# A change to a kernel

A Trainium2 kernel in raw Bass. Each change is traced through the code before it is run; then its result is given, and at the end why.

## The inputs

From the reference program:

~~~python
D_MODEL = 1024
BATCH = 1
SEQ = 512
DEPTH = 1
SSM_HEADDIM = 64
SSM_HEADS = 16
SSM_INNER = SSM_HEADS * SSM_HEADDIM
SSM_GROUPS = 2
SSM_HPG = SSM_HEADS // SSM_GROUPS
SSM_STATE = 64
CONV_K = 4
CHUNK = 128
CONV_DIM = SSM_INNER + 2 * SSM_GROUPS * SSM_STATE
ATT_HEADS = 8
ATT_HEADDIM = 128
ATT_INNER = ATT_HEADS * ATT_HEADDIM
Q_BLOCK = 128
N_BRANCHES = 2
EPS = 1e-6
IN_SPLITS = (SSM_INNER, CONV_DIM, SSM_HEADS, ATT_INNER, ATT_INNER, ATT_INNER, ATT_INNER, ATT_HEADS, N_BRANCHES * D_MODEL)
IN_COLS = int(sum(IN_SPLITS))
DEPTH_2 = 2
N_A = DEPTH_2 // 2
N_B = DEPTH_2 - N_A
N_HEADS = 16
HEAD_DIM = D_MODEL // N_HEADS
CONV_W = 31
FFN_DIM = 2816
FFN_CONV_W = 3
PLE_DIM = 256
LN_EPS = 1e-5
DN_ALPHA = (2.0 * DEPTH_2) ** 0.25
DN_BETA = (8.0 * DEPTH_2) ** -0.25
_drawn_inputs = setup_inputs
def setup_inputs(seed=0):
    out = dict(first_inputs(seed))
    for name, value in second_inputs(seed + 1).items():
        if name != "x":
            out[name + "_2"] = value
    return out
def setup_inputs(seed=0):
    import zlib
    import numpy as np
    out = dict(_drawn_inputs(seed))
    spreads = {}
    factors = {'b_ada': 8.0,
     'norm_w': 4.372,
     'conv_b': 25.32,
     'd_skip': 200.0,
     'ssm_norm_w': 6.897,
     'b_gate': 29.973,
     'a_pw1_b_2': 8.0,
     'a_dw_b_2': 6.556,
     'a_ln_g_2': 75.281,
     'a_ln_b_2': 70.806,
     'a_pw2_b_2': 24.338,
     'ffn_conv_b_2': 8.0}
    for name, (base, spread) in spreads.items():
        noise = np.random.default_rng([zlib.crc32(name.encode()), seed]).standard_normal(out[name].shape)
        drawn = base * np.exp(spread * noise) if base else spread * noise
        out[name] = __import__('jax').numpy.asarray(drawn.astype(out[name].dtype))
    for name, factor in factors.items():
        out[name] = (out[name] * factor).astype(out[name].dtype)
    return out
~~~

## The kernel

This version passes the check below. Parts that the changes do not touch are left out, as marked.

~~~python
from contextlib import ExitStack
import numpy as np
import concourse.bass as bass
from concourse import mybir
F32 = mybir.dt.float32
F32R = mybir.dt.float32r
BF16 = mybir.dt.bfloat16
ACT = mybir.ActivationFunctionType
ALU = mybir.AluOpType
AX_X = mybir.AxisListType.X
P = 128
D = 1024
T = 512
KC = D // P
NT = T // P
SSM_HEADS, SSM_P, SSM_N, SSM_GROUPS = 16, 64, 64, 2
# ... lines 17 to 22 left out
SB_HEADS, SB_DIM = 16, 64
DW_K = 31
PAD = DW_K - 1
TAPS, QUADS = 4, 4
PE_TAPS = TAPS * QUADS
LAST_TAPS = PE_TAPS + TAPS
HSW = T + TAPS * QUADS
# ... lines 30 to 50 left out
V_BANKS = (4, 0)
# ... lines 52 to 107 left out
def build(nc, w, w_ada, w_gate, c_row, w_small, w_ple, p_t, x_t, par, out):
    with ExitStack() as ctx:
# ... lines 110 to 116 left out
        H = at("H", 16, [P, KC, T], F32R)
# ... lines 118 to 121 left out
        A = 96
# ... lines 123 to 163 left out
        KS = at("KS", A + 0, [P, SB_HEADS, T], F32R)
# ... lines 165 to 218 left out
        TRIR = small("TRIR", [P, P + 1], F32R)
# ... lines 220 to 224 left out
        PS = ctx.enter_context(nc.psum_tensor("PS", [P, 8, T], F32))
# ... lines 226 to 245 left out
        slot_done = sem("slot_done")
        tok_done = sem("tok_done")
        bank_free = sem("bank_free")
# ... lines 249 to 270 left out
        hs_in = [sem("hs_in0"), sem("hs_in1"), sem("hs_in2")]
# ... lines 272 to 329 left out
        def _(pool):
# ... lines 331 to 391 left out
            def first_lo(m):
                pool.wait_ge(hi_ready, m + 1)
                nc.gpsimd.tensor_tensor(L[:, m, :], XN[:, m, :], H[:, m, :].bitcast(F32), ALU.subtract).then_inc(h_ready, 1)
# ... lines 395 to 407 left out
            for n, (base, cm) in enumerate(((0, 1), (TAPS - 1, -1))):
                pool.wait_ge(i32_ready, n + 1)
                nc.gpsimd.affine_select(out=I32[:], in_=I32[:], compare_op=ALU.is_ge, fill=0.0, base=base,
                                        pattern=[[-TAPS * cm, 32]], channel_multiplier=cm).then_inc(i32_ready, 1)
            ln_lo("w_out", L, X, H)
# ... lines 413 to 422 left out
            for stage in ("pw2", "down0", "wo"):
                ln_lo(stage, L, X, H)
# ... lines 425 to 433 left out
        def _(sp):
# ... lines 435 to 456 left out
            def stack(m):
# ... lines 458 to 460 left out
                for g in range(4):
                    rows_g = HC[32 * g:32 * g + 32, m, 0:HSW]
                    shifted = bass.AP(rows_g.tensor, rows_g.offset, [list(rows_g.ap[0]), [1, TAPS], [1, HSW]])
                    sp.dma_start(HS[:, m % 3, g, :], shifted).then_inc(hs_in[m % 3], 16)
# ... lines 465 to 476 left out
        def _(pe):
            own = None
            def product(ps, wh, wl, xh, xl, start, stop, skip=False):
                nc.tensor.matmul(ps, wh, xh, start=start, stop=False, skip_group_check=skip)
                nc.tensor.matmul(ps, wh, xl, start=False, stop=False, skip_group_check=skip)
                return nc.tensor.matmul(ps, wl, xh, start=False, stop=stop, skip_group_check=skip)
# ... lines 483 to 516 left out
            hl, ylh = (H, L), (YH, YL)
            def normed(n):
                return h_ready, lambda k: KC * n + k + 1
            def token_major(stage, before_last=lambda: None):
                kp = KC // V_S
                for j in range(COUNT[stage]):
# ... lines 523 to 529 left out
                    for c in range(NT):
                        cc = slice(c * P, (c + 1) * P)
                        ps = PS[:, V_BANKS[g] + c, :]
                        for kk in range(kp):
                            k = kp * part + kk
                            wh, wl = WH[:, p, NT * kk:NT * kk + NT, :], WL[:, p, NT * kk:NT * kk + NT, :]
                            nc.tensor.matmul(ps, H[:, k, cc], wh, start=k == 0, stop=False)
                            nc.tensor.matmul(ps, H[:, k, cc], wl, start=False, stop=False)
                            mm = nc.tensor.matmul(ps, L[:, k, cc], wh, start=False, stop=k == KC - 1)
# ... lines 539 to 609 left out
            for k in range(KC):
                pe.wait_ge(h_ready, k + 1)
                for j in range(2):
                    if k == 0:
                        pe.wait_ge(w_lo, j + 1)
                    for u in range(2):
                        i = u * KC + k
                        mm = product(PS[:, 2 * j + u, :], WH[:, j, i, :], WL[:, j, i, :], H[:, k, :], L[:, k, :], k == 0,
# ... lines 618 to 621 left out
            for k in range(KC):
                mm = product(PS[0:SMALL, 4, :], SWH[:, k, :], SWL[:, k, :], H[:, k, :], L[:, k, :], k == 0, k == KC - 1)
# ... lines 624 to 630 left out
            def running_sums():
                ones = ONEC.to_broadcast([P, P])
                ps = PS[:, 6, 0:24 * NT].rearrange("p (c h) -> p c h", c=NT)
                total = PS[:, 6, 24 * NT:24 * NT + SSM_HEADS * NT].rearrange("p (c h) -> p c h", c=NT)
                pe.wait_ge(da_ready, 1)
                nc.tensor.matmul(ps, TRIU[:], DA[:], start=True, stop=True, skip_group_check=True)
                for n in range(1, NT):
                    nc.tensor.matmul(ps[:, n:NT, SSM_HEADS:24], ones, DA[:, 0:NT - n, SSM_HEADS:24], start=False,
                                     stop=True, skip_group_check=True)
                nc.tensor.matmul(total, ones, DA[:, :, 0:SSM_HEADS], start=False, stop=True,
                                 skip_group_check=True).then_inc(cs_ps, 1)
# ... lines 642 to 723 left out
            def seg(h):
# ... lines 725 to 728 left out
                ps = PS[:, 6 + h % 2, :]
                nc.tensor.matmul(ps, SEL[:, h:h + 1].to_broadcast([P, P]), CSX[:], start=True, stop=False)
                nc.tensor.matmul(ps, IDB[:], M_SSM[:].unsqueeze(1).to_broadcast([P, NT, P]), start=False,
                                 stop=True).then_inc(seg_ps, 1)
            def y(i):
# ... lines 734 to 740 left out
                for c in range(NT):
                    cc = slice(c * P, (c + 1) * P)
                    for u in range(2):
                        h = 2 * i + u
                        mm = nc.tensor.matmul(PS[u * 64:u * 64 + 64, 4 + i % 2, cc], XD[:, c, h * 64:h * 64 + 64],
                                              MT[:, h % 4, cc], start=c == 0, stop=True, skip_group_check=True)
                    for u in range(2 if c else 0):
                        mm = nc.tensor.matmul(PS[u * 64:u * 64 + 64, 4 + i % 2, cc],
                                              ST[g * 64:g * 64 + 64, c - 1, (r + u) * 64:(r + u) * 64 + 64],
                                              CE[g * 64:g * 64 + 64, r + u, cc], start=False, stop=True,
                                              skip_group_check=True)
                mm.then_inc(y_ps, 1)
            seg(0)
            seg(1)
            for i in range(KC):
                for u in range(2):
                    slot_step(2 * KC + 2 * i + u, "q", (hl, hl))
                    if i + 1 < KC:
                        seg(2 * i + 2 + u)
                y(i)
            gemm("z", (hl, hl))
            for j in range(COUNT["k"]):
                slot(Step(j), "k", (hl, hl))
                if j == 0:
                    norm()
            gemm("ssm_out", ((YHS, YL), hl), normed(N_SSM))
            token_major("v")
            def logits(i):
                h, qb = divmod(i, NT)
                n = (qb + 1) * P
                if i < 2:
                    pe.wait_ge(bank_free, GROUP0["v"] + 1)
                else:
                    pe.wait_ge(p_exp, i - 1)
                ps = PS[:, 4 + i % 2, :]
                nc.tensor.matmul(ps[:, qb * P:n], IDB[:], M_FOX[:], start=True, stop=False, skip_group_check=True)
                nc.tensor.matmul(ps[:, 0:n], QK[:, h, qb * P:n], QK[:, KC + h, 0:n], start=False, stop=False,
                                 skip_group_check=True)
                nc.tensor.matmul(ps[:, 0:n], SEL[:, 32 + h:33 + h].to_broadcast([P, P]), CSX[:, 0:n], start=False,
                                 stop=True, skip_group_check=True).then_inc(lg_ready, 1)
            def turn(i):
                h, qb = divmod(i, NT)
                pe.wait_ge(pn_ready, i + 1)
                if i:
                    pe.wait_ge(pt_ready, i)
                for kc in range(qb + 1):
                    mm = nc.tensor.transpose(PS[:, 6, kc * P:(kc + 1) * P], TT[:, i % 4, kc * P:(kc + 1) * P], IDENT[:])
                mm.then_inc(tr_ready, 1)
            def values(h):
                pe.wait_ge(pt_ready, NT * (h + 1))
                if h:
                    pe.wait_ge(ot_ready, h)
                for kc in range(NT):
                    mm = nc.tensor.matmul(PS[:, 7, kc * P:T], VTOK_F[:, kc, h * P:(h + 1) * P], PT[:, kc, kc * P:T],
                                          start=kc == 0, stop=True, skip_group_check=True)
                mm.then_inc(pv_done, 1)
            def att_out_first(u, k, x):
                g, b = SLOT0["att_out"], GROUP0["att_out"] % 2
                if (u, k) == (1, 0):
                    pe.wait_ge(w_lo, g + 1)
                    pe.wait_ge(bank_free, GROUP0["att_out"] - 1)
                i = u * KC + k
                return product(PS[:, 2 * b + u, :], WH[:, g % 2, i, :], WL[:, g % 2, i, :], x[0][:, k, :], x[1][:, k, :],
                               k == 0, k == KC - 1)
            n = NT * FOX_HEADS
            for i in range(n + 3):
                if i < n:
                    logits(i)
                    slot_step(i, "za", (hl, hl))
                else:
                    for k in ((0, 1), (2, 3), (4,))[i - n]:
                        mm = att_out_first(1, k, hl)
                if i >= 3 and (i - 3) % NT == NT - 1:
                    values((i - 3) // NT)
                if 2 <= i < n + 2:
                    turn(i - 2)
            for u, k in [(0, k) for k in range(6)] + [(1, k) for k in range(5, KC)] + [(0, k) for k in range(6, KC)]:
                if u == 0:
                    pe.wait_ge(ya_lo, k + 1)
                mm = att_out_first(u, k, hl if u else (YH, YLA))
            mm.then_inc(slot_done, 1)
# ... lines 822 to 836 stand in the diff
                    for g in range(4):
                        r = slice(32 * g, 32 * g + 32)
                        mm = nc.tensor.matmul(PS[r, tap_bank(m), :], DG[:, p, q, r],
                                              HS[:, m % 3, g, TAPS * q:TAPS * q + T], start=q == 0, stop=q == quads - 1,
                                              skip_group_check=True)
                mm.then_inc(cp_ps, 1)
            first_slot("pw1", "w_out", (hl, hl), True)
            for m in range(1, KC):
                slot(Step(m), "pw1", (hl, hl))
                if m == 2:
                    pe.wait_ge(cv_ready, 1)
                    nc.tensor.matmul(M0, CHUNKC.to_broadcast([P, P]), CV[:, 0, :], start=True,
                                     stop=True).then_inc(cm_ps, 1)
                if m < KC - 2:
                    taps(m - 1)
            for m in range(KC - 3, KC):
                taps(m)
            pe.wait_ge(cv_sum, KC - 2)
            pe.wait_ge(cv_sq_sum, KC - 2)
            for h in range(2):
                nc.tensor.matmul(PS[:, 4 + h, :], MEANC.to_broadcast([P, P]), ACCV[:, h].rearrange("p a t -> p (a t)"),
                                 start=True, stop=False, skip_group_check=True)
            for h in range(2):
                pe.wait_ge(cv_ready, KC + h)
                nc.tensor.matmul(PS[:, 4 + h, 0:HT], MEANC.to_broadcast([P, P]), CV[:, KC - 1, cols(h)], start=False,
                                 stop=True, skip_group_check=True)
                pe.wait_ge(st_acc, 2 * LN_AFTER["conv"] + h + 1)
                nc.tensor.matmul(PS[:, 4 + h, HT:T], MEANC.to_broadcast([P, P]), SQV[:, (KC - 1) % 2, cols(h)], start=False,
                                 stop=True, skip_group_check=True).then_inc(lst_ps, 1)
            mixed("pw2", (ylh, ylh), after="conv")
            def feed_forward(layer, mix):
                gate = f"gate{layer}"
                def ple(j):
                    if j == 1:
                        pe.wait_ge(bank_free, GROUP0[gate])
                    if j >= 2:
                        pe.wait_ge(pg_used, KC // 2 * layer + j - 1)
                    for u in range(2):
                        m = 2 * j + u
                        for k in range(PC):
                            mm = product(PS[:, ple_bank(layer, j) + u, :], WPH[:, k, m * P:(m + 1) * P],
                                         WPL[:, k, m * P:(m + 1) * P], PPH[:, k, :], PPL[:, k, :], k == 0, k == PC - 1)
                    mm.then_inc(pg_ready, 1)
                pe.wait_ge(ple_lo, layer + 1)
                ple(0)
                ple(1)
                ln_stats(mix, 1)
                ple(2)
                ple(3)
                first_slot(gate, mix, (hl, hl), False)
                for j in range(1, COUNT[gate]):
                    if j == 1:
                        pe.wait_ge(pg_used, KC // 2 * (layer + 1))
                    slot(Step(j), gate, (hl, hl))
                gemm(f"up{layer}", (hl, hl))
                down = f"down{layer}"
                for j in range(COUNT[down] // DOWN_S):
                    for part in range(DOWN_S):
                        pe.wait_ge(ff_lo, FC * layer + min(KC * (part + 1), FC))
                        if j == 3 and part == DOWN_S - 1:
                            last_slot(down, ((FH, FL), (FH, FL)))
                        else:
                            slot(Step(j), down, ((FH, FL), (FH, FL)), mul=DOWN_S, part=part, ks=min(KC, FC - part * KC),
                                 last=part == DOWN_S - 1 - (j == 3),
                                 midway=(lambda: ln_shift(down)) if j == 1 and part == 0 else None)
            feed_forward(0, "pw2")
            first_slot("q1", "down0", (hl, hl), True)
            for j in range(1, COUNT["q1"]):
                slot(Step(j), "q1", (hl, hl))
            gemm("k1", (hl, hl))
            def zs(h):
                pb, c = (h % 2) * 64, h // 2
                r = slice(pb, pb + 64)
                if h == 0:
# ... lines 911 to 916 stand in the diff
                order = (0, 1, 3, 2)
                reg = {kc: flat[:, SB_OFF[kc]:SB_OFF[kc] + T - kc * P] for kc in order}
                for kc in order:
                    nc.tensor.matmul(reg[kc], KS[:, h, kc * P:(kc + 1) * P], QHH[:, h, kc * P:T], start=kc != 3,
                                     stop=True, skip_group_check=True)
                for kc in order:
                    nc.tensor.matmul(reg[kc], KS[r, h, kc * P:(kc + 1) * P], QL[r, c, kc * P:T], start=False,
                                     stop=True, skip_group_check=True)
                for kc in order:
                    mm = nc.tensor.matmul(reg[kc][:, 0:P], IDB[:], M_SB[:], start=False, stop=True,
                                          skip_group_check=True)
                mm.then_inc(sz_ps, 1)
            token_major("v1", lambda: zs(0))
            def tri(h):
                if h == 0:
                    pe.wait_ge(tri_ready, 1)
                flat = sb_bank(h)
                for ex, ready in ((EXH[h % 2] if h else EXHS, sp_hi), (EXL[h % 2], sp_lo)):
                    pe.wait_ge(ready, 2 * h + 1)
                    for kc in (1, 2, 3, 0):
                        if kc == 0:
                            pe.wait_ge(ready, 2 * h + 2)
                        for jc in range(kc, NT):
                            o = SB_OFF[kc] + (jc - kc) * P
                            w = T - jc * P
                            lhs = TRIR[:, 0:P] if kc == jc else TRIR[:, P:P + 1].to_broadcast([P, P])
                            mm = nc.tensor.matmul(flat[:, o:o + w], lhs, ex[:, SB_OFF[jc]:SB_OFF[jc] + w],
                                                  start=False, stop=True, skip_group_check=True)
                mm.then_inc(tri_done, 1)
            def sb_values(h, kcs):
                if kcs[0] == 0:
                    pe.wait_ge(a_ready, h + 2)
                    if h >= 2:
                        pe.wait_ge(so_lo, h)
                for kc in kcs:
                    for u in range(2):
                        mm = nc.tensor.matmul(PS[u * 64:u * 64 + 64, 4 * u + 3, kc * P:T],
                                              VTOK[:, kc, (h + u) * 64:(h + u) * 64 + 64],
                                              AW[AW_OF[h + u]][:, SB_OFF[kc]:SB_OFF[kc] + T - kc * P], start=kc == 0,
                                              stop=True, skip_group_check=True)
                if kcs[-1] == NT - 1:
                    mm.then_inc(sb_pv, 1)
            for i in range(SB_HEADS + 2):
                if 1 <= i < SB_HEADS:
                    zs(i)
                if 1 <= i <= SB_HEADS:
                    tri(i - 1)
                if i >= 3 and i % 2:
                    sb_values(i - 3, (0,))
                if i >= 4 and i % 2 == 0:
                    sb_values(i - 4, (1, 2, 3))
            sb_values(SB_HEADS - 2, (1, 2, 3))
            mixed("wo", ((SYH, SYL), (SYH, SYL)), (so_lo, lambda k: max(2 * k + 2, SB_HEADS - 1)))
            feed_forward(1, "wo")
            ln_stats("down1", 1)
        @block.scalar
        def _(act):
            own = Chain(act, act_own)
            a = nc.scalar.activation
            tables = nc.scalar.preload_act_table_set
            def split_hi(s, mul, g):
                if isinstance(s.val(), int) and s.val(mul, g) >= NSLOTS:
                    return
                p = s.odd(mul, g)
                act.wait_ge(raw_in[p], 16 * s.half(mul, g) + 16)
                if not (isinstance(s.val(), int) and s.val(mul, g) < 2):
                    act.wait_ge(slot_done, s.val(mul, g - 1))
                a(WH[:, p], RAW[:, p], ACT.Copy).then_inc(w_hi, 1)
            def slots(stage, body, per=0, tail=0, head=0, split_first=True):
                g0 = SLOT0[stage]
                def one(s):
                    if split_first or not (isinstance(s.val(), int) and s.val() == 0):
                        split_hi(s, 1, g0 + 1)
                    body(s, s.odd(1, GROUP0[stage]))
                steps(act, own, COUNT[stage], per, one, tail=tail, head=head)
            def evacuated(s, stage):
                act.wait_ge(slot_done, s.val(1, SLOT0[stage] + 1))
            def squares(src, ready):
                tables("sqrt_and_others")
                for p in range(NP):
# ... lines 997 to 1034 left out
            for m in range(KC):
# ... lines 1036 to 1040 left out
                a(H[:, m, :], XN[:, m, :], ACT.Identity, bias=ADAV[:, m:m + 1], scale=GX[:, m:m + 1])
# ... lines 1042 to 1165 left out
            def half_hi(g, half):
# ... lines 1167 to 1173 left out
                elif g == SLOT0["att_out"] + 1:
# ... lines 1175 to 1225 left out
            def rms_hi(stage, h, p):
                act.wait_ge(lt_ready, 2 * NP * LN_AFTER[stage] + NP * h + p + 1)
                a(pair(H, p, cols(h)), pair(X, p, cols(h)), ACT.Copy).then_inc(lhi_ready, 1)
# ... lines 1229 to 1310 left out
            def ln_out(stage, h, p, g, b):
# ... lines 1312 to 1315 left out
                a(pair(H, p, cols(h)), pair(X, p, cols(h)), ACT.Copy).then_inc(lhi_ready, 1)
# ... lines 1317 to 1413 left out
            def k1_hi(s, p):
                evacuated(s, "k1")
                for u in range(2):
                    ins = a(KS[64 * u:64 * u + 64, 4 * s.first + u:4 * s.first + 4:2, :],
# ... lines 1418 to 1480 left out
        def _(dve):
# ... lines 1482 to 1520 left out
            own.did(v.tensor_copy(TRIR[:, 0:P], TRI[:]))
            v.tensor_copy(TRIR[:, P:P + 1], NEGC).then_inc(tri_ready, 1)
# ... lines 1523 to 1556 left out
            def xbc(s):
                p = s.odd(1, GROUP0["xbc"])
                evacuated(s, "xbc")
                for tap in range(CONV_K):
                    d = tap
                    for u in range(2):
# ... lines 1563 to 1565 left out
                        ps = PS[:, 2 * p + u:2 * p + u + 1, :]
                        if tap == 0:
                            own.did(v.tensor_scalar(dst, ps, w_, dcol("conv_b", m), ALU.mult, ALU.add))
                        else:
                            ins = v.scalar_tensor_tensor(dst[:, :, d:T], ps[:, :, 0:T - d], w_, dst[:, :, d:T],
# ... lines 1571 to 1631 left out
            for i in range(2 * NT):
                c, half = divmod(i, 2)
                dve.wait_ge(xt_ps, i + 1)
                ps = PS[:, 6 + i % 2, :].rearrange("p (h d) -> p h d", d=SSM_P)
                hs = slice(half * 8, half * 8 + 8)
                fs = slice(half * T, (half + 1) * T)
                def scaled(dst, which):
                    return v.tensor_tensor(dst[:, c, fs].rearrange("p (h d) -> p h d", d=SSM_P), ps,
# ... lines 1640 to 1867 left out
            def pw1(s):
# ... lines 1869 to 1880 left out
                for n in range(taps):
# ... lines 1882 to 1892 left out
                    elif n < 2:
# ... lines 1894 to 1956 left out
            def ln_front(stage, first=1.0, ahead=lambda: None):
# ... lines 1958 to 1963 left out
                def group(j):
                    bank = 2 * ((b0 + j) % 2)
                    ps = PS[:, bank:bank + 2, :]
                    if j == 0 and first != 1.0:
                        ins = v.scalar_tensor_tensor(pair(X, j), pair(X, j), first, ps, ALU.mult, ALU.add)
                    else:
                        ins = v.tensor_tensor(pair(X, j), pair(X, j), ps, ALU.add)
# ... lines 1971 to 2130 left out
            def k1_lo(s, p):
                dve.wait_ge(qk_hi, COUNT["q1"] + s.first + 1)
                for u in range(2):
                    r, other = slice(64 * u, 64 * u + 64), slice(64 - 64 * u, 128 - 64 * u)
                    hs = slice(4 * s.first + u, 4 * s.first + 4, 2)
                    ins = v.tensor_tensor(KS[other, hs, :], PS[r, 2 * p:2 * p + 2, :], KS[r, hs, :].bitcast(F32),
# ... lines 2137 to 2176 left out
    both = lambda a, b: [(_unit(a, j), _unit(b, j)) for j in range(a.shape[1] // P)]
# ... lines 2178 to 2193 left out
def _params(i):
# ... lines 2195 to 2207 left out
    dw = np.asarray(i["a_dw_w_2"]).reshape(DW_K, KC, 4, 32)[0:LAST_TAPS].reshape(QUADS + 1, TAPS, KC, 4, 32)
# ... lines 2209 to 2241 left out
~~~

## The check

Each version is built for the chip and then run in the instruction-level simulator with its race detector on. The run must end, and the outputs must be finite and agree with the reference within bounds. A version can fail by a data race, a semaphore race, a deadlock, NaN or inf, wrong values, a read of memory that it has not written, or a refusal by the build. The simulator fills memory that was never written with NaN and refuses most reads of bytes that still belong to an earlier tile.

## Change 1, to the kernel above

~~~diff
--- before.py
+++ after.py
@@ -822,15 +822,19 @@
             for j in range(1, COUNT["att_out"]):
                 slot(Step(j), "att_out", ((YH, YLA), hl))
             mixed("w_out", ((MH, ML), (MH, ML)), (mg_lo, lambda k: k + 1))
+            def idle(ps, x, n):
+                for _ in range(n):
+                    nc.tensor.matmul(ps, TRIR[:, 0:P], x, start=True, stop=True, skip_group_check=True)
             def taps(m):
                 p = m % 2
                 pe.wait_ge(dg_ready, m + 1)
-                pe.wait_ge(hs_in[m % 3], 16 * TAPS * (m // 3 + 1))
                 if m == KC - 1:
                     pe.wait_ge(cm_done, 1)
-                elif m == KC - 2:
+                    idle(PS[:, 7, :], H[:, 0, :], 12)
+                pe.wait_ge(hs_in[m % 3], 16 * TAPS * (m // 3 + 1))
+                if m == KC - 2:
                     pe.wait_ge(bank_free, GROUP0["pw1"] + KC)
-                elif m:
+                elif m and m < KC - 1:
                     pe.wait_ge(cv_ready, m)
                 quads = QUADS + (m == KC - 1)
                 for q in range(quads):
@@ -911,6 +915,8 @@
                     pe.wait_ge(bank_free, GROUP0["v1"] + 1)
                 if h == 1:
                     pe.wait_ge(tok_free, 1)
+                if h in (2, 3):
+                    idle(PS[:, 7, :], KS[:, 0, :], 4)
                 if h >= 2:
                     pe.wait_ge(a_ready, h - 1)
                 flat = sb_bank(h)
~~~

### Trace

1. The diff, hunk by hunk.
 - Hunk 1a adds `idle(ps, x, n)`: n matmuls, stationary `TRIR[:, 0:P]`, moving `x`, `start=True`, no semaphore.
 - Hunk 1b, in `taps(m)`: the `hs_in[m % 3]` wait moves below the `cm_done` wait. For m = KC-1 = 7, 12 idle matmuls read `H[:, 0, :]` and write PSUM bank 7. The `elif` chain is recast.
 - Hunk 2, in `zs(h)`: for h = 2 and 3, four idle matmuls read `KS[:, 0, :]` and write bank 7, before the `a_ready` wait.

2. Are all waits of `taps` kept? m=0: dg_ready 1, hs_in[0] 64, nothing more, as before. m=3: dg_ready 4, hs_in[0] 16*4*2 = 128, then cv_ready 3. m=6: hs_in[0] 192, then bank_free GROUP0["pw1"]+8. m=7: dg_ready 8, cm_done 1, idle, hs_in[1] 16*4*3 = 192; `m < KC - 1` keeps it out of the cv_ready branch, as the old chain did. Every wait still precedes the first tap matmul. The DMAs into HS come from SP, and the idle matmuls do not read HS, so the late wait is harmless. The move cannot form a cycle by itself, since cm_done and hs_in were both awaited before at the same point.

3. Are the operands legal? TRIR is `[P, P + 1]` F32R, and its slice gives 128x128. H and KS are F32R with 512 columns, and the output is one bank of 512 fp32. This is the form `tri` uses, with the same stationary slice and an F32R pair. The 12 outputs fit one bank each time.

4. Who writes TRIR before `taps(7)`? DVE does, in its setup: `own.did(v.tensor_copy(TRIR[:, 0:P], TRI[:]))`, then the column copy with `tri_ready`. PE awaits `tri_ready` only in `tri(0)`, much later. Is the early read unordered? DVE is strict FIFO by the Trainium skill's TensorE page, and PE has already awaited `cv_ready` values up to 5, which come with DVE's convolution work far down the stream. The second copy follows the first on DVE; only the first is on the `own` chain. The ordering is therefore transitive and does not need `tri_ready`.

5. Does `H[:, 0, :]` still hold the pw1 input at m=7? H is written by `ln_out` and `rms_hi`; the next rewrite belongs to stage pw2, whose products PE issues after `taps(7)`. The conv normalisation feeds `ylh`, that is YH and YL. Whether another tensor overlays H's 16 KiB after the last pw1 slot is in left-out allocation lines. No printed writer does so.

6. Is bank 7 free at `taps(7)`? pw1 uses its group banks below 4 and the conv statistics use 4 and 5, later. `tap_bank` and the bank of `M0` are in left-out lines. The waits give a hint: m=7 alone needs `cm_done`, so it takes over M0's bank, while m=6 takes a pw1 bank. If M0 is bank 7, the idle writes are ordered behind its reader, and the real taps then begin with `start=q == 0`, which overwrites. If bank 7 were instead the ordinary tap bank, the read of m=5's result would be unordered, since only cv_ready 5 has been awaited. The printed lines do not settle this; no conflict is shown.

7. Is bank 7 free in `zs(2)` and `zs(3)`? `sb_values` writes `4 * u + 3`, banks 3 and 7, first at i=3. The loop at i=3 runs `zs(3)`, `tri(2)`, then `sb_values(0, (0,))`, so both idle groups precede it, and kc == 0 starts with `start=True`. Scores take 512+384+256+128 = 1280 columns, 2.5 banks, leaving the fourth bank of each half.
 The earlier user is token_major v1, `V_BANKS = (4, 0)`, with banks 4 to 7 first. `zs(0)` awaits `bank_free` GROUP0["v1"]+1 and `zs(1)` awaits `tok_free` 1. Then `tri(0)` awaits sp_hi and sp_lo, from engines past that evacuation. This closes.

8. Is `KS[:, 0, :]` complete at h=2? `k1_hi` fills one partition half and `k1_lo` the `other` half; `zs(0)` already read all 128 partitions of it, columns 0 to 511. Could it be overwritten once head 0 is finished? An AW or EX buffer laid over head 0 would be in left-out lines; none printed shows it.

9. Is there a deadlock risk in hunk 2? The idle matmuls wait on nothing and signal nothing, so semaphore totals stay the same. TRIR is covered by `tri_ready`, awaited in `tri(0)` at i=1.

10. Weighing: all values are discarded, counts are unchanged, and no fault is certain. The riskiest new access is the bank 7 write in `taps(7)`, apparently closed by `pe.wait_ge(cm_done, 1)` just above it. A PSUM race is the remaining possibility, with overlays of H or KS behind it. The forecast is a pass.

Verdict before the run: it passes the check (chance of passing: 77 in 100).

### Result

The version passed the check. It also gave the right result on a Trainium2 chip.

## Why change 1 passed

A near version failed with a data race:

~~~text
PsumBankConflict: PSUM bank conflict (core 0): PE WRITE(PS) and the earlier Activation READ(PS) both use PSUM bank 3, partitions 0-31, and nothing orders them: the earlier instruction is Activation instruction #689 and engine PE is only synchronized with Activation instructions through #688.
Prior Instruction I-9142 : ACT Activation wait:S[slot_done]>=107 out=[dt.float32@VTOK_108_set+3584:[[4096, 128], [1, 512]]] in=[dt.float32@PS_set+1536:[[4096, 128], [1, 512]], 0, 1, 0] func=ActivationFunctionType.Copy  update:S[bank_free]++1
[cut]
~~~

From that version to this one:

~~~diff
--- before.py
+++ after.py
@@ -917,5 +917,5 @@
                     pe.wait_ge(tok_free, 1)
                 if h in (2, 3):
-                    idle(PS[:, 4 * (h % 2) + 3, :], KS[:, 0, :], 4)
+                    idle(PS[:, 7, :], KS[:, 0, :], 4)
                 if h >= 2:
                     pe.wait_ge(a_ready, h - 1)
~~~

The easiest place to break is the idle group in `zs(2)`. It stands before `pe.wait_ge(a_ready, h - 1)`, while the v1 results may still be leaving PSUM.

The near version wrote `PS[:, 4 * (h % 2) + 3, :]`, which is bank 3 at h = 2 and bank 7 at h = 3. Its message names Activation #689 reading `PS_set+1536`, and 1536 = 3*512 is bank 3. It writes `VTOK` from 3584 = 3*1024 + 512, so c = 3 in the second 512 columns. That fits `V_BANKS = (4, 0)`, with the second group on banks 0 to 3. PE was synchronized only through #688, although `tri(0)` had already waited on `sp_hi` and `sp_lo`.

The passing version names bank 7 for both heads. Bank 7 is likely c = 3 of the first group, whose release `zs(0)` awaits with `pe.wait_ge(bank_free, GROUP0["v1"] + 1)`. #689 itself increments `bank_free`, likely the later count that PE had not awaited. After v1, the printed lines of the base kernel next write bank 3 in `sb_values` at i = 3, after `pe.wait_ge(a_ready, h + 2)`.

The rule comes from the message and the Trainium skill's PSUM page: accesses of two engines to one bank and quadrant must be ordered. The line that sets the group `g` in `token_major` is left out.

The trace in hindsight. Step 7 decided it, with the `bank_free` wait in `zs(0)` and `sb_values` first running at i = 3. Its support "from engines past that evacuation" is unproven and not needed: in the near run, PE past `tri(0)` still did not cover #689. Step 10 ranked the `taps(7)` write as the riskiest. The near run shows the bank choice in `zs(2)` is at least as sharp. Steps 5, 6 and 8 rested on left-out lines: the overlays of H and KS, and `tap_bank` with `M0`. Step 4 assumed DVE as the source of `cv_ready`, and step 7 assumed the v1 bank order. The pass settles these doubts for the simulator. The chip run gave right values, but it does not show the ordering for every timing.

To carry over. When filler matmuls are placed ahead of an existing wait, check for each PSUM bank they write that PE has already awaited the last reader of that very bank, since a wait that frees one group of banks does not free the next group's.
